# A change to a kernel

A Trainium2 kernel in raw Bass. Each change is traced through the code before it is run; then its result is given, and at the end why.

## The inputs

From the reference program:

~~~python
D_MODEL = 1024
BATCH = 1
SEQ = 256
DEPTH = 1
MEM_LEN = 256
D_MIX = D_MODEL
D_RWKV = D_MIX // 2
D_CONV = D_MIX - D_RWKV
RWKV_HEAD = 64
RWKV_HEADS = D_RWKV // RWKV_HEAD
CONV_WIDTH = 31
DECAY_LORA = 64
AAA_LORA = 64
MV_LORA = 32
GATE_LORA = 128
XA_HEADS = 4
XA_HEAD_DIM = D_MODEL // XA_HEADS
D_FF = -(-8 * D_MODEL // (3 * 256)) * 256
RMS_EPS = 1e-6
LN_EPS = 1e-5
GN_EPS = 64e-5
DECAY_SCALE = math.exp(-0.5)
N_RWKV_COLS = 3 * D_RWKV + DECAY_LORA + AAA_LORA + GATE_LORA
N_IN_FIRST = 2 * D_CONV + N_RWKV_COLS
N_IN_REST = N_IN_FIRST + MV_LORA
DEPTH_2 = 2
N_MIXERS = 2
N_A_LAYERS = (DEPTH_2 + N_MIXERS - 1) // N_MIXERS
N_B_LAYERS = DEPTH_2 // N_MIXERS
ATTN_HEAD_DIM = 128
ATTN_HEADS = D_MODEL // ATTN_HEAD_DIM
MOBA_BLOCK = 256
MOBA_TOPK = 3
Q_CHUNK = 128
ROPE_THETA = 10000.0
SSM_EXPAND = 2
SSM_D_INNER = SSM_EXPAND * D_MODEL
SSM_HEAD_DIM = 64
SSM_HEADS = SSM_D_INNER // SSM_HEAD_DIM
SSM_GROUPS = 8
SSM_HEADS_PER_GROUP = SSM_HEADS // SSM_GROUPS
def setup_inputs(seed=0):
    out = dict(first_inputs(seed))
    for name, value in second_inputs(seed + 1).items():
        if name != "x":
            out[name + "_2"] = value
    return out
def setup_inputs(seed=0):
    import zlib
    import numpy as np
    out = dict(_drawn_inputs(seed))
    spreads = {}
    factors = {'conv_ln_b': 3.551,
     'k_k': 7.281,
     'lnx_b': 4.956,
     'ffn1_norm_2': 3.38,
     'ffn2_norm_2': 3.835,
     'attn_q_norm_2': 8.0,
     'attn_k_norm_2': 8.0,
     'ssm_conv_b_2': 4.496,
     'ssm_norm_2': 8.103}
    for name, (base, spread) in spreads.items():
        noise = np.random.default_rng([zlib.crc32(name.encode()), seed]).standard_normal(out[name].shape)
        drawn = base * np.exp(spread * noise) if base else spread * noise
        out[name] = __import__('jax').numpy.asarray(drawn.astype(out[name].dtype))
    for name, factor in factors.items():
        out[name] = (out[name] * factor).astype(out[name].dtype)
    return out
~~~

## The kernel

This version passes the check below. Parts that the changes do not touch are left out, as marked.

~~~python
import math
from collections import namedtuple
from contextlib import ExitStack
import concourse.bass as bass
from concourse import mybir
F32 = mybir.dt.float32
F32R = mybir.dt.float32r
I32 = mybir.dt.int32
ALU = mybir.AluOpType
ACT = mybir.ActivationFunctionType
AX = mybir.AxisListType
P = 128
# ... lines 13 to 15 left out
KC = D // P
# ... lines 17 to 21 left out
G = 8
# ... lines 23 to 29 left out
FIRST = {}
_n = 0
for _name, _count in STREAM:
    FIRST[_name] = _n
# ... lines 34 to 40 left out
CCOLS = [("ident", 128), ("pair", 128), ("ones", 128), ("upper", 128), ("future", 128),
         ("s_lt_t", 64), ("s_le_t", 64), ("eye64", 64), ("off1T", 64), ("off", 384), ("inv_freq", 64), ("pair32", 32), ("spread", 128), ("rmask", 4), ("gsel", 8)]
# ... lines 43 to 51 left out
def build_program(nc, W, cols, rows, post_gains, consts, x_in, mem_in, pos_in, out):
    with ExitStack() as ctx:
# ... lines 54 to 60 left out
        h_hi = sb("h_hi", KC * T, F32R)[:].rearrange("p (c t) -> p c t", c=KC)
        h_lo = sb("h_lo", KC * T, F32R)[:].rearrange("p (c t) -> p c t", c=KC)
# ... lines 63 to 66 left out
        acs_hi, gsel = g_hi_t[0:64, 512:768], g_hi_t[0:64, 768:776]
        acs_mov = g_lo_t[0:64, :].rearrange("p (t r l) -> p t r l", t=TT, r=4)
# ... lines 69 to 82 left out
        ident_r, future_r = rounded[:, 0:P], rounded[:, P:2 * P]
        PS = ctx.enter_context(nc.psum_tensor("PS", [P, 8, 512], F32))
# ... lines 85 to 166 left out
        bcT = region(o, 4096).rearrange("p (c t) -> p c t", c=16); o += 4096
# ... lines 168 to 172 left out
        Btok = Btok_r.rearrange("p (g n) -> p g n", g=G)
        dtT, acs_parts = Btok_r[0:32, 0:T], Btok_r[0:64, T:2 * T]
        ctmp = xn_t[:].rearrange("p (q n) -> p q n", q=4)
        LT = xn_t[:, 0:1024].rearrange("p (q r l) -> p q r l", q=2, r=4)
        Wd = xn_t[:, 1024:2048].rearrange("p (q r l) -> p q r l", q=2, r=4)
# ... lines 178 to 187 left out
        dta2 = sm(128).rearrange("p (t h) -> p t h", t=TT)
        nacs, dec0, eacs = sm(64), sm(32), sm(32)
        cvar, cstd, crstd, bst, bag = sm(2), sm(2), sm(2), sm(12), sm(4)
        ymean, ynvar, ynstd, ynrstd = sm(16), sm(16), sm(16), sm(16)
        ysms, ysstd, ysr = sm(16), sm(16), sm(16)
        NAMES = ("half_done hi_ready lo_ready hT_hi g_mult g_hi_ready yf_ready yf_hi o_hi o_ready ysT_hi "
                 "conv1_ready rounded_ready warm_ready x_part y_first g_dx wdt_split dt_step acsT_step gain_loaded gain_read "
                 "params_loaded x_loaded mem_loaded pos_loaded out_stored dve_step ssq_ready ms_ready "
                 "std_ready xn_ready xT_ready hT_ready silu_ready act_ready yssq_ready yms_ready ystd_ready "
                 "zero_ready ka_ready bonus_ready   pad_ready pin_ready glu_ready q_mixed lora_ready wa_done g_done decay_ready a_ready g_ready "
                 "kmT_ready vm_ready kkraw_ready kksq_ready kksum_done kkmax_step bonus_in bonus_sum_done "
                 "ab_ready tok_done tok_ready gram_done gram_ready invq_done invq_ready invx_done inv_ready "
                 "at_done at_ready ru_done ru_ready u_done u_ready xa_done xa_ready gt_done gt_ready rt_done rt_ready z_done z_ready yc_done yc_ready ynvar_step  "
                 "yn_ready ynT_done yT_ready conv_ready convT_done cvar_step  cn_ready cnT_done "
                 "convY_ready score_done nmax_ready exp_ready prob_ready probT_done probT_ready o_done qT_ready "
                 "x1_loaded ssq_own y_half z_part consts_loaded sin_ready qk_normed  rows_loaded kk_used scan_done "
                 "invP_ready rk_ready g_sum qk_evac qk_sq qk_ms qk_std qk_roped qkT_done qkT_ready v_ready "
                 "trig_step        acs_done acs_ready decay2_done "
                 "diag_ready conv_mm conv_evac conv4_ready xbc_ready z_ready2 sT_done sT_ready g_cb g_lt g_w g_y g_st g_stready g_xdt g_xdec "
                 "g_yev ys_sq ys_ms ys_std ysn_ready ysT_done ysT_ready").split()
        S = namedtuple("Signals", NAMES)(*[sem(n) for n in NAMES])
        loaded = [sem(f"loaded{r}") for r in range(R)]
        def done(eng, name, slot, i=0):
            eng.wait_ge(S.half_done, LOOP * i + 2 * (FIRST[name] + slot) + 2)
        PE_TAPS = [(c, back) for c in (2, 3) for back in range(31)]
        TAP_GROUPS = [PE_TAPS[i:i + 4] for i in range(0, len(PE_TAPS), 4)]
# ... lines 214 to 219 stand in the diff
            return 4 + 2 * (b % 2) if b else 0
        block = ctx.enter_context(nc.Block())
        W3 = W.rearrange("s p (h n) -> s p h n", h=2)
        @block.gpsimd
        def _(pool):
            tt = nc.gpsimd.tensor_tensor
            c16 = lambda ap: ap.rearrange("p (s t) -> p s t", s=16)
            for k in range(3):
                if k:
                    pool.wait_ge(S.gain_read, k)
                else:
                    pool.wait_ge(S.pin_ready, 1)
                pool.dma_start(post_gain[:], post_gains[k:k + 1, :].broadcast_to([P, D])).then_inc(S.gain_loaded, 16)
                if k == 0:
                    pool.wait_ge(S.xT_ready, 4)
                    nc.gpsimd.memset(ones65, 0.0).then_inc(S.zero_ready, 1)
                    pool.wait_ge(S.zero_ready, 1)
                    nc.gpsimd.memset(c65(ones65)[:, :, 0:1], 1.0)
                    nc.gpsimd.memset(c65(dec65)[:, :, 0:1], 0.0)
                    nc.gpsimd.memset(c65(inv65)[:, :, 0:1], 0.0).then_inc(S.zero_ready, 1)
                    pool.wait_ge(S.kkraw_ready, 1)
                    tt(tmp, kk, kk, ALU.mult).then_inc(S.kksq_ready, 1)
                    pool.wait_ge(S.bonus_in, 1)
                    pool.wait_ge(S.scan_done, 1)
                    tt(c16(r_f), c16(r_f), Pc[:, :, 1:65], ALU.mult)
                    pool.wait_ge(S.invP_ready, 1)
                    tt(c16(k_f), c16(k_f), inv16, ALU.mult).then_inc(S.rk_ready, 1)
                    pool.wait_ge(S.kk_used, 1)
                    tt(c16(kk), c16(kk), Pc[:, :, 0:64], ALU.mult).then_inc(S.rk_ready, 1)
                    pool.wait_ge(S.pin_ready, 11)
                    tt(glu, glu, usig, ALU.mult).then_inc(S.glu_ready, 1)
                    pool.wait_ge(S.conv_ready, 1)
                    pool.wait_ge(S.conv_evac, 1)
                    pool.wait_ge(S.yc_done, 4)
                    pool.dma_start(MEM, mem_in.rearrange("(t p) d -> p t d", p=P)).then_inc(S.mem_loaded, 16)
            tr = trig.rearrange("p (s t f) -> p s t f", s=2, t=TT)
            pool.wait_ge(S.trig_step, 2)
            for q, src in enumerate((q_r, k_r)):
                s4 = src.rearrange("p (t h d) -> p t h d", t=TT, h=8)
                w2 = rt2.rearrange("p (t h d) -> p t h d", t=TT, h=8)
                pool.wait_ge(S.qk_normed, q + 1)
                if q:
                    pool.wait_ge(S.qk_roped, q)
                for t in range(TT):
                    sin = tr[:, 0, t, :].unsqueeze(1).broadcast_to([P, 8, 64])
                    tt(w2[:, t, :, 0:64], s4[:, t, :, 64:128], sin, ALU.mult)
                    last = tt(w2[:, t, :, 64:128], s4[:, t, :, 0:64], sin, ALU.mult)
                last.then_inc(S.sin_ready, 1)
            pool.wait_ge(S.rows_loaded, 16)
            pool.wait_ge(S.sT_ready, 10)
            pool.wait_ge(S.decay2_done, 2)
            r4 = lambda ap: ap.rearrange("p (r d) -> p r d", r=4)
            b4 = lambda ap: ap.unsqueeze(2).broadcast_to([P, 4, 64])
# ... lines 273 to 278 stand in the diff
                g, t = n // 2, n % 2
                b = n % 2
                gs = slice(g * 256, (g + 1) * 256)
                if n >= 2:
                    pool.wait_ge(S.g_y, n - 1)
                tt(r4(xdt[:, b, :]), r4(xtok[:, t, gs]), b4(dt_[:, t * 32 + 4 * g:t * 32 + 4 * g + 4]), ALU.mult)\
                    .then_inc(S.g_xdt, 1)
                if n >= 2:
                    pool.wait_ge(S.g_sum, n - 1)
                tt(r4(dx[:, b, :]), r4(xtok[:, t, gs]), b4(row("d_skip")[:, 4 * g:4 * g + 4]), ALU.mult)\
                    .then_inc(S.g_dx, 1)
                if n >= 2:
                    gate(n - 2)
            gate(2 * G - 2)
            gate(2 * G - 1)
        @block.sync
        def _(sp):
            for t in range(TT):
                sp.dma_start(X[:, t, :], x_in[t * P:(t + 1) * P, :]).then_inc((S.x_loaded, S.x1_loaded)[t], 16)
            for n in range(R):
                if n == 1:
                    sp.wait_ge(S.params_loaded, 16)
                sp.dma_start(raw[:, 2 * n:2 * n + 2, :], W3[n]).then_inc(loaded[n], 16)
            with sp.Fori(1, NSLOTS // R) as i:
                for r in range(R):
                    sp.wait_ge(S.lo_ready, i * (2 * R) + (2 * r + 2 - 2 * R))
# ... lines 305 to 313 left out
        def _(pe):
            mm = nc.tensor.matmul
# ... lines 316 to 326 left out
            def products(out, lhs, rhs, start, stop):
                mm(out, lhs[0], rhs[0], start=start, stop=False)
                mm(out, lhs[0], rhs[1], start=False, stop=False)
                return mm(out, lhs[1], rhs[0], start=False, stop=stop)
            def feat_half(n, bank, j, i=0, normed=None):
                pe.wait_ge(S.lo_ready, LOOP * i + n + 1)
                for c in range(KC):
# ... lines 334 to 336 left out
                    last = products(PS[:, bank, j * T:(j + 1) * T], (w_hi[:, n % H, cs], w_lo[:, n % H, cs]),
                                    (h_hi[:, c, :], h_lo[:, c, :]), c == 0, c == KC - 1)
# ... lines 339 to 351 left out
            def rows_last(n, his, los, bank, first=S.y_first, half=S.y_half):
                pe.wait_ge(S.lo_ready, n + 2)
                for t, hs_ in ((0, (0, 1)), (1, (0,)), (1, (1,))):
                    ts = slice(t * P, (t + 1) * P)
                    for j in range(2):
                        for h in hs_:
                            hs = slice(h * 512, (h + 1) * 512)
                            last = products(PS[:, bank + 2 * t + h, :], (his[j][:, ts], los[j][:, ts]),
                                            (w_hi[:, (n + j) % H, hs], w_lo[:, (n + j) % H, hs]), False, j == 1)
                        if t and hs_ == (1,):
                            last.then_inc(S.half_done, 1)
                    if t == 0:
                        last.then_inc(first, 1)
                    elif hs_ == (0,):
                        last.then_inc(half, 1)
            def rows_matrix(name, bank, n=4, first=0, normed=None, last_of_x=False):
                for j in range(2 * n):
                    if normed is not None:
                        pe.wait_ge(S.hT_ready, 8 * normed + j + 1)
                    if last_of_x and j == 2 * n - 2:
                        rows_last(2 * (FIRST[name] + first) + j, [h_hi[:, (j + q) % KC, :] for q in range(2)],
                                  [h_lo[:, (j + q) % KC, :] for q in range(2)], bank)
                        break
                    rows_half(2 * (FIRST[name] + first) + j, h_hi[:, j % KC, :], h_lo[:, j % KC, :], bank, j == 0,
                              j == 2 * n - 1)
            def ffn(f):
                k = [3, 4, 6, 7, 9][f]
                def gate_up(b, i=0, ii=0):
                    if b >= 2:
                        pe.wait_ge(S.act_ready, ii * 2 + (NB * f + b - 1))
                    feat_slot(ffn_half(f, "G", b), gate_bank(b), i, None if b else k)
                    feat_slot(ffn_half(f, "U", b), gate_bank(b) + 1, i)
                def down(b, i=0, ii=0):
                    pe.wait_ge(S.act_ready, ii * 2 + (NB * f + b + 1))
                    if b == NB - 1:
                        rows_last(ffn_half(f, "D", b), [g_hi[:, b % 2, j, :] for j in range(2)],
# ... lines 388 to 402 left out
            def attention(a, src_q, src_k, src_v, dtiles, first, causal):
                for h in range(4):
                    for t in range(TT):
                        keys = P if causal and t == 0 else T
                        out_ = PS[:, h, t * T:t * T + keys]
                        if causal:
                            mm(PS[:, h, t * T + t * P:t * T + (t + 1) * P], future_r, ident_r, start=True, stop=False)
# ... lines 410 to 412 left out
                        for q, ks in enumerate(parts):
                            for j in range(dtiles):
                                c = (first + h) * dtiles + j
                                last = mm(PS[:, h, t * T + ks.start:t * T + ks.stop], src_q[:, c, t * P:(t + 1) * P],
# ... lines 417 to 429 left out
                def output(h):
                    pe.wait_ge(S.probT_ready, 4 * a + h + 1)
                    for j in range(dtiles):
# ... lines 433 to 435 left out
                        for m in range(2):
                            t0 = m * P if causal else 0
                            last = mm(PS[:, o_ // 2, at + t0:at + T], src_v[:, m, c * P:(c + 1) * P],
# ... lines 439 to 449 left out
            for n in range(11):
# ... lines 451 to 453 left out
                if n == 2:
                    pe.wait_ge(S.lora_ready, 3)
                    for q, rows_ in enumerate((slice(0, 64), slice(64, 128))):
                        for c in range(4):
                            at = PAT["wa_up"][0] + c * P
                            last = mm(PS[:, 4 + 2 * q + c // 2, c % 2 * T:(c % 2 + 1) * T], ptab[rows_, at:at + P],
                                      Q[rows_, 12, :], start=True, stop=True)
                    last.then_inc(S.wa_done, 1)
                if n == 4:
                    pe.wait_ge(S.a_ready, 1)
                    for c in range(4):
                        last = mm(PS[:, 6 + c // 2, c % 2 * T:(c % 2 + 1) * T], pc("g_up", c * P, P), Q[:, 13, :],
# ... lines 466 to 468 left out
                    for c in range(4):
                        last = mm(PS[32 * c:32 * c + 32, 4, 0:T], cn("pair32"), tmp[:, c * T:(c + 1) * T], start=True,
                                  stop=True)
                    last.then_inc(S.kksum_done, 1)
                if n == 6:
                    pe.wait_ge(S.kkmax_step, 3)
                    pe.wait_ge(S.g_ready, 1)
                    for c in range(4):
                        rows_ = slice(32 * c, 32 * c + 32)
                        last = mm(PS[:, 4 + c, 0:T], cn("spread")[rows_, :], tmp[rows_, 0:T], start=True, stop=True)
                    last.then_inc(S.kkmax_step, 1)
                if n == 8:
                    pe.wait_ge(S.bonus_in, 1)
                    pe.wait_ge(S.kk_used, 1)
                    for c in range(2):
                        last = mm(PS[:, 4 + c, :], cn("pair"), tmpb[:, c * 512:(c + 1) * 512], start=True, stop=True)
# ... lines 485 to 507 left out
            def gram(bank, lhs, rhs, t, at=0):
                for h, ch, c, hp, cp, tok in chunks(t):
                    last = mm(PS[cp:cp + 64, bank + h % 2, at + c * 64:at + (c + 1) * 64],
# ... lines 511 to 513 left out
            def blockmul(bank, lhs, rhs, t):
                for h, ch, c, hp, cp, tok in chunks(t):
                    last = mm(PS[cp:cp + 64, bank, h * 64:(h + 1) * 64], lhs[cp:cp + 64, h * 64:(h + 1) * 64],
# ... lines 517 to 528 left out
            def conv_taps(k):
# ... lines 530 to 534 left out
                for i, (c, back) in enumerate(TAP_GROUPS[k]):
                    last = mm(PS[:, 7, (c - 2) * T + back:(c - 1) * T], diag[k % 2][:, i, :],
# ... lines 537 to 563 left out
            def state_kv(t):
                for c, cs in enumerate(pairs):
                    for g in range(2 * t, min(2 * t + 2, NCK - 1)):
                        mm(PS[:, 4 + g, cs], K_t[half(g), t, cs], V_t[half(g), t, cs], start=c == 0, stop=False)
            def state_bu(g):
                for c, cs in enumerate(pairs):
                    last = mm(PS[:, 4 + g, cs], B_t[half(g), g // 2, cs], U0[half(g), g // 2, cs], start=False,
# ... lines 571 to 573 left out
            def state_gz(g):
                pe.wait_ge(S.z_ready, g)
                pe.wait_ge(S.gt_ready, g)
                for c, cs in enumerate(pairs):
                    last = mm(PS[:, 4 + g, cs], GT[:, g - 1, c, :], Zs[g - 1][:, c, :], start=False, stop=c == 3)
                last.then_inc(S.z_done, 1)
            def carry(g, bank):
                for c, cs in enumerate(pairs):
                    mm(PS[:, bank, cs], ident, ident, start=True, stop=False)
                    last = mm(PS[:, bank, cs], XA[half(g), g // 2, cs], B_t[half(g), g // 2, cs], start=False, stop=True)
                last.then_inc(S.gt_done, 1)
            def reads(t, bank):
                for h, ch, c, hp, cp, tok in chunks(t):
                    at = t * T + c * 64
                    last = mm(PS[hp:hp + 64, bank + ch, at:at + 64], XA[cp:cp + 64, t, h * 64:(h + 1) * 64],
# ... lines 589 to 591 left out
            def rows_own(t):
                for h in range(8):
                    hs = slice(h * 64, (h + 1) * 64)
                    for lhs, rhs in ((RKTs[t], V_t), (RBTs[t], U0)):
                        for ch in range(2):
                            cp = 64 * ch
                            last = mm(PS[cp:cp + 64, Y_BANK[2 * t + ch], hs], lhs[cp:cp + 64, hs],
# ... lines 599 to 602 left out
            def rows_carried(g):
                t, cp = g // 2, 64 * (g % 2)
                for c, cs in enumerate(pairs):
                    last = mm(PS[cp:cp + 64, Y_BANK[g], cs], RT[:, t * 512 + c * P + cp:t * 512 + c * P + cp + 64],
# ... lines 607 to 647 left out
            def mixed_rows(js):
                for j in js:
                    pe.wait_ge(S.yf_ready, [1, 1, 1, 1, 2, 2, 3, 3][j])
                    rows_half(2 * FIRST["w_out"] + j, h_hi[:, j, :], h_lo[:, j, :], 0, j == 0, False)
# ... lines 652 to 661 left out
            rows_last(2 * FIRST["w_out"] + 6, [h_hi[:, j, :] for j in (6, 7)], [h_lo[:, j, :] for j in (6, 7)], 0)
# ... lines 663 to 714 left out
            for n in range(16):
# ... lines 716 to 718 left out
                if n == 0:
                    pe.wait_ge(S.wdt_split, 2)
                    for c in range(KC):
                        cs = slice(c * 32, (c + 1) * 32)
                        last = products(PS[0:32, 3, 0:T], (wdt_hi[:, cs], wdt_lo[:, cs]), (h_hi[:, c, :], h_lo[:, c, :]),
# ... lines 724 to 730 left out
                if n == 5:
                    pe.wait_ge(S.dt_step, 7)
                    for t in range(TT):
                        mm(PS[:, 2, t * 32:(t + 1) * 32], cn("upper"), dta[:, t, :], start=True, stop=True)
                    mm(PS[:, 2, 64:96], cn("ones"), dta[:, 0, :], start=True, stop=True).then_inc(S.acs_done, 1)
                    for t in range(TT):
                        last = mm(PS[0:64, 3, t * P:(t + 1) * P], dta2[:, t, :], cn("upper"), start=True, stop=True)
                    last.then_inc(S.acsT_step, 1)
            def to_tokens(ns):
                for n in ns:
                    if n < 4:
                        pe.wait_ge(S.xbc_ready, 32)
                    else:
                        pe.wait_ge(S.sT_ready, n - 3)
                    for q in range(4):
                        if n < 8:
                            src = xsT[:, n % 4 * 4 + q, n // 4 * P:(n // 4 + 1) * P]
                        else:
                            src = bcT[:, (n - 8) * 4 + q, 0:P]
                        last = nc.tensor.transpose(PS[:, 4 + n % 4, q * P:(q + 1) * P], src, ident)
                    last.then_inc(S.sT_done, 1)
            pe.wait_ge(S.acs_ready, 1)
            pe.wait_ge(S.acsT_step, 4)
            rows_matrix("z", 0)
            to_tokens(range(4))
            pe.wait_ge(S.z_ready2, 4)
# ... lines 757 to 778 stand in the diff
                if t == 0:
                    pe.wait_ge(S.g_xdec, g + 1)
                    if g >= 1:
                        pe.wait_ge(S.g_stready, g)
                    mm(PS[:, 6, 0:256], Btok[:, g, :], xdec[:, g % 2, :], start=True, stop=True).then_inc(S.g_st, 1)
                else:
# ... lines 785 to 790 stand in the diff
                if n >= 2:
                    pe.wait_ge(S.g_sum, n - 1)
                for r in range(4):
# ... lines 794 to 802 stand in the diff
                pe.wait_ge(S.ysn_ready, 2 * n + 2)
                for j in range(2):
                    for t in range(TT):
                        c = 2 * n + j
                        last = nc.tensor.transpose(PS[:, n % 4, j * T + t * P:j * T + (t + 1) * P],
                                                   y_s[:, t, c * P:(c + 1) * P], ident)
                last.then_inc(S.ysT_done, 1)
            for n in range(4):
                out_transposes(n)
            for n in range(8):
                pe.wait_ge(S.ysT_ready, 2 * n + 2)
                if n == 7:
                    rows_last(2 * (FIRST["ssm_out"] + n), [h_hi[:, j, :] for j in (6, 7)],
                              [h_lo[:, j, :] for j in (6, 7)], 4)
                    break
                for j in range(2):
                    c = (2 * n + j) % KC
                    rows_half(2 * (FIRST["ssm_out"] + n) + j, h_hi[:, c, :], h_lo[:, c, :], 4, n == 0 and j == 0, False)
                if n < 4:
                    out_transposes(n + 4)
            norm(9)
            ffn(4)
        @block.scalar
        def _(act):
            A = nc.scalar.activation
            cursor = [0]
            def split(last, i=0):
                while cursor[0] <= min(last, 2 * NSLOTS - 1):
                    n = cursor[0]
                    if n % 2 == 0:
                        act.wait_ge(loaded[n // 2 % R], i * (16 * LOOP // 2 // R) + 16 * (n // 2 // R + 1))
                    if n >= H:
                        act.wait_ge(S.half_done, LOOP * i + n - H + 1)
                    A(w_hi[:, n % H, :], raw[:, n % (2 * R), :], ACT.Copy).then_inc(S.hi_ready, 1)
                    cursor[0] += 1
# ... lines 838 to 842 left out
            def stats(k, src=X, parts=0):
# ... lines 844 to 849 left out
                A(std[:, 0:1], ssq[:, 0:1], ACT.Sqrt, bias=eps, scale=1.0 / D).then_inc(S.std_ready, 1)
# ... lines 851 to 860 left out
                A(std[:, 1:2], ssq[:, 2:3], ACT.Sqrt, bias=ms[:, 1:2], scale=1.0 / D).then_inc(S.std_ready, 1)
            def to_h(k):
                for c in range(KC):
# ... lines 864 to 866 left out
                    A(h_hi[:, c, :], PS[:, 4 + c % 4, c // 4 * T:(c // 4 + 1) * T], ACT.Copy, scale=pc("gain", 8 * k + c))\
# ... lines 868 to 873 left out
            def ysquare(k, bank, name, slot):
# ... lines 875 to 878 left out
                A(ystd[:, 0:1], yssq[:, 0:1], ACT.Sqrt, bias=eps, scale=1.0 / D).then_inc(S.ystd_ready, 1)
# ... lines 880 to 885 left out
                A(ystd[:, 1:2], yssq[:, 2:3], ACT.Sqrt, bias=yms[:, 1:2], scale=1.0 / D).then_inc(S.ystd_ready, 1)
            def ffn(f):
                def silu(b, i=0, ii=0):
                    n = ffn_half(f, "G", b)
# ... lines 890 to 911 left out
            def attention(a, scale, causal):
                def exps(h):
                    act.wait_ge(S.nmax_ready, 4 * a + h + 1)
                    for t in range(TT):
                        keys, s = (P if causal and t == 0 else T), 2 * h + t
                        last = A(prob[:, s, 0:keys], PS[:, h, t * T:t * T + keys], ACT.Exp, bias=nmax[:, s:s + 1],
# ... lines 918 to 931 left out
            act.dma_start(rtab[:], rows.broadcast_to([P, NR_])).then_inc(S.rows_loaded, 16)
# ... lines 933 to 941 left out
            for n in range(11):
# ... lines 943 to 956 left out
                if n == 2:
# ... lines 958 to 962 left out
                    for c in range(4):
                        A(decay[:, c * T:(c + 1) * T], PS[:, 4 + c // 2, c % 2 * T:(c % 2 + 1) * T], ACT.Sigmoid,
                          bias=pc("w0", c))
                    for c in range(4):
                        last = A(a_f[:, c * T:(c + 1) * T], PS[:, 6 + c // 2, c % 2 * T:(c % 2 + 1) * T], ACT.Sigmoid,
                                 bias=pc("a0", c))
                    last.then_inc(S.a_ready, 1)
                    act.wait_ge(S.a_ready, 1)
                    for c in range(4):
                        last = A(tmpb[:, c * T:(c + 1) * T], a_f[:, c * T:(c + 1) * T], ACT.Identity,
                                 bias=ka_rest[:, c:c + 1], scale=pc("k_a", c))
                    last.then_inc(S.ka_ready, 1)
                    A(inv16, decay.rearrange("p (s t) -> p s t", s=16), ACT.Exp, scale=DECAY)
                    A(c65(dec65)[:, :, 1:65], decay.rearrange("p (s t) -> p s t", s=16), ACT.Exp, scale=-DECAY)                        .then_inc(S.decay_ready, 1)
# ... lines 977 to 1011 left out
            for c in (2, 3):
                last = A(conv[:, c * T:(c + 1) * T], PS[:, 7, (c - 2) * T:(c - 1) * T], ACT.Identity, bias=pc("conv_b", c))
# ... lines 1014 to 1024 left out
            for c in range(4):
                A(YF[:, c, :], PS[:, 6 + c // 2, c % 2 * T:(c % 2 + 1) * T], ACT.Silu, bias=pc("ln_b", c),
                  scale=pc("ln_g", c)).then_inc(S.convY_ready, 1)
            act.wait_ge(S.convY_ready, 4)
            A(h_hi[:, 0:4, :], YF[:, 0:4, :], ACT.Copy).then_inc(S.yf_hi, 1)
# ... lines 1030 to 1032 left out
            for n in range(2):
                cs = slice(4 + 2 * n, 6 + 2 * n)
                act.wait_ge(S.yT_ready, n + 1)
                A(h_hi[:, cs, :], YF[:, cs, :], ACT.Copy).then_inc(S.yf_hi, 1)
# ... lines 1037 to 1060 left out
            def outputs(a, first, banks):
                for n in range(banks):
                    act.wait_ge(S.o_done, [0, 4, 6][a] + n + 1)
                    A(h_hi[:, first + 2 * n:first + 2 * n + 2, :], PS[:, n, :].rearrange("p (c t) -> p c t", c=2),
# ... lines 1065 to 1103 left out
            def conv_silu(c):
                act.wait_ge(S.conv4_ready, c + 1)
                dst = (xsT if c < 16 else bcT)[:, c % 16, :]
                A(dst, ctmp[:, c // 2 % 4, c % 2 * T:(c % 2 + 1) * T], ACT.Silu).then_inc(S.xbc_ready, 1)
            for n in range(16):
                when_done("xbc", n)
                if n >= 4:
                    act.wait_ge(S.xbc_ready, 2 * n - 6)
                for j in range(2):
                    c = 2 * n + j
                    A(ctmp[:, n % 4, j * T:(j + 1) * T], PS[:, xbc_bank(n), j * T:(j + 1) * T], ACT.Identity,
                      bias=pc("sconv_b", c), scale=pc("sconv_w", 3 * 32 + c)).then_inc(S.conv1_ready, 1)
                if n == 0:
                    act.wait_ge(S.dt_step, 1)
                    A(dtT, PS[0:32, 3, 0:T], ACT.Copy).then_inc(S.dt_step, 1)
                if n == 6:
                    act.wait_ge(S.acsT_step, 1)
                    A(gsel, ctab[0:64, CAT["gsel"][0]:CAT["gsel"][0] + 8], ACT.Copy)
                    A(acs_hi, PS[0:64, 3, 0:T], ACT.Copy).then_inc(S.acsT_step, 1)
                if n == 2:
                    act.wait_ge(S.dt_step, 4)
                    act.wait_ge(S.rows_loaded, 16)
                    A(aexp, row("a_log"), ACT.Exp)
                    A(dte, dte, ACT.Exp, scale=-1.0).then_inc(S.dt_step, 1)
                    act.wait_ge(S.dt_step, 5)
                    A(dte, dte, ACT.Ln, bias=1.0).then_inc(S.dt_step, 1)
                if n:
                    conv_silu(2 * n - 2)
                    conv_silu(2 * n - 1)
            conv_silu(30)
# ... lines 1134 to 1140 stand in the diff
                for b in range(4):
                    if half and b == 2:
                        act.wait_ge(S.z_part, 2)
                    if half and b == 3:
                        done(act, "z", 7)
                    at = half * 1024 + b % 2 * 512
                    A(z_s[:, b // 2, at:at + 512], PS[:, b, :], ACT.Silu).then_inc(S.z_ready2, 1)
            def tokens_in(ns):
                for n in ns:
                    act.wait_ge(S.sT_done, n + 1)
                    if n < 8:
                        dst = xtok[:, n // 4, n % 4 * 512:(n % 4 + 1) * 512]
                    else:
                        dst = Btok[:, (n - 8) * 4:(n - 7) * 4, :].rearrange("p g n -> p (g n)")
                    A(dst, PS[:, 4 + n % 4, :], ACT.Copy).then_inc(S.sT_ready, 1)
# ... lines 1156 to 1169 stand in the diff
                if n >= 1:
                    act.wait_ge(S.ys_sq, n)
# ... lines 1172 to 1186 stand in the diff
                        act.wait_ge(S.g_y, n - 2)
                    A(stT[:, g % 2, :], PS[:, 6, 0:256], ACT.Copy).then_inc(S.g_stready, 1)
                if n >= 3:
                    gated_square(n - 3)
                if n in (4, 8):
                    split(2 * FIRST["ssm_out"] + n // 4 + 1)
                if n == G + 3:
                    act.wait_ge(S.ys_ms, 1)
                    A(ysstd[:, 0:G], ysms[:, 0:G], ACT.Sqrt).then_inc(S.ys_std, 1)
            for n in range(2 * G - 3, 2 * G):
                gated_square(n)
            split(2 * FIRST["ssm_out"] + 3)
            for c in range(16):
                if c == KC:
                    act.wait_ge(S.ys_ms, 2)
                    A(ysstd[:, G:2 * G], ysms[:, G:2 * G], ACT.Sqrt).then_inc(S.ys_std, 1)
                act.wait_ge(S.ysT_done, c // 2 + 1)
                if c >= KC:
                    split(2 * FIRST["ssm_out"] + c - KC + 4)
                    act.wait_ge(S.half_done, 2 * FIRST["ssm_out"] + c - KC + 1)
                A(h_hi[:, c % KC, :], PS[:, c // 2 % 4, c % 2 * T:(c % 2 + 1) * T], ACT.Copy,
                  scale=pc("ssm_norm", c)).then_inc(S.ysT_hi, 1)
            warm_sqrt()
            split(2 * FIRST["ssm_out"] + 17)
            norm(9, ("ssm_out", 7))
            ffn(4)
        @block.vector
        def _(dve):
# ... lines 1215 to 1221 left out
            def split(last, i=0):
                while cursor[0] <= min(last, 2 * NSLOTS - 1):
                    n = cursor[0]
                    dve.wait_ge(S.hi_ready, LOOP * i + n + 1)
                    v.tensor_tensor(w_lo[:, n % H, :], raw[:, n % (2 * R), :], w_hi[:, n % H, :].bitcast(F32),
                                    ALU.subtract).then_inc(S.lo_ready, 1)
                    cursor[0] += 1
# ... lines 1229 to 1243 left out
            def to_h(k):
                for c in range(KC):
                    dve.wait_ge(S.hT_hi, 8 * k + c + 1)
                    v.scalar_tensor_tensor(h_lo[:, c, :], PS[:, 4 + c % 4, c // 4 * T:(c // 4 + 1) * T],
                                           pc("gain", 8 * k + c), h_hi[:, c, :].bitcast(F32), ALU.mult, ALU.subtract)\
# ... lines 1249 to 1309 left out
            def ffn(f):
                def hidden(b, i=0, ii=0):
                    n = ffn_half(f, "G", b)
# ... lines 1313 to 1372 left out
            v.tensor_copy(ident_r, ident)
            v.tensor_copy(future_r, cn("future")).then_inc(S.rounded_ready, 1)
# ... lines 1375 to 1426 left out
            b8 = lambda m: m.unsqueeze(1).broadcast_to([P, 8, 64])
# ... lines 1428 to 1445 left out
            for t in range(TT):
# ... lines 1447 to 1450 left out
                m24 = lambda m: m.unsqueeze(1).unsqueeze(1).broadcast_to([P, 2, 4, 64])
# ... lines 1452 to 1482 left out
            def carry(g, bank):
                dve.wait_ge(S.gt_done, g)
                v.tensor_tensor(GT[:, g - 1, :, :], PS[:, bank, :].rearrange("p (c d) -> p c d", c=4),
                                cn("pair").unsqueeze(1).broadcast_to([P, 4, P]), ALU.mult).then_inc(S.gt_ready, 1)
# ... lines 1487 to 1506 left out
            b8h = lambda s_, t: s_[:, 8 * t:8 * t + 8].unsqueeze(2).broadcast_to([P, 8, 64])
# ... lines 1508 to 1529 left out
            def yf_low(n):
                cs = [slice(0, 4), slice(4, 6), slice(6, 8)][n]
                dve.wait_ge(S.yf_hi, n + 1)
                v.tensor_tensor(h_lo[:, cs, :], YF[:, cs, :], h_hi[:, cs, :].bitcast(F32), ALU.subtract)\
# ... lines 1534 to 1563 left out
            def outputs(a, first, banks):
                for n in range(banks):
                    dve.wait_ge(S.o_hi, [0, 4, 6][a] + n + 1)
                    cs = slice(first + 2 * n, first + 2 * n + 2)
                    v.tensor_tensor(h_lo[:, cs, :], PS[:, n, :].rearrange("p (c t) -> p c t", c=2),
                                    h_hi[:, cs, :].bitcast(F32), ALU.subtract).then_inc(S.o_ready, 1)
# ... lines 1570 to 1589 left out
            for q, (src, gain) in enumerate(((q_r, "q_gain"), (k_r, "k_gain"))):
# ... lines 1591 to 1594 left out
                step(v.tensor_tensor(hd(src), hd(src), qkr[:, qs].unsqueeze(2).broadcast_to([P, 16, 128]), ALU.mult))
                v.tensor_tensor(hd(src), hd(src), row(gain).unsqueeze(1).broadcast_to([P, 16, 128]), ALU.mult)\
# ... lines 1597 to 1600 left out
                for t in range(TT):
                    cos = tr[:, 1, t, :].unsqueeze(1).broadcast_to([P, 8, 64])
# ... lines 1603 to 1625 left out
            for c in range(32):
# ... lines 1627 to 1638 left out
                                                      ALU.mult)
                    step(last)
                    for q in range(2):
                        last = v.tensor_copy(dta2[:, :, q * 32:(q + 1) * 32], dta)
                    last.then_inc(S.dt_step, 1)
                if c == 14:
                    dve.wait_ge(S.acs_done, 1)
                    step(v.tensor_scalar(nacs, PS[:, 2, 0:64], -1.0, None, ALU.mult))
                    v.tensor_tensor(dec0, nacs[:, 0:32], PS[:, 2, 64:96], ALU.add).then_inc(S.acs_ready, 1)
                if c == 18:
                    dve.wait_ge(S.acsT_step, 2)
                    v.tensor_copy(acs_parts[0:32, :], acs_hi[0:32, :].bitcast(F32))
                    step(v.tensor_tensor(acs_parts[32:64, :], PS[32:64, 3, 0:T], acs_hi[32:64, :].bitcast(F32),
                                         ALU.subtract))
                    for t in range(TT):
                        v.tensor_tensor(acs_mov[:, t, :, :],
                                        acs_parts[:, t * P:(t + 1) * P].unsqueeze(1).broadcast_to([64, 4, P]),
                                        ctab[0:64, CAT["rmask"][0]:CAT["rmask"][0] + 4].unsqueeze(2)
                                        .broadcast_to([64, 4, P]), ALU.mult).then_inc(S.acsT_step, 1)
                if c % 2 == 0:
                    when_done("xbc", c // 2)
                dve.wait_ge(S.conv1_ready, c // 2 * 2 + 2)
                ps = PS[:, xbc_bank(c // 2), c % 2 * T:(c % 2 + 1) * T]
                dst = ctmp[:, c // 2 % 4, c % 2 * T:(c % 2 + 1) * T]
                for back in (1, 2):
                    step(v.scalar_tensor_tensor(dst[:, back:T], ps[:, 0:T - back], pc("sconv_w", (3 - back) * 32 + c),
# ... lines 1665 to 1671 stand in the diff
            b4 = lambda ap: ap.unsqueeze(2).broadcast_to([P, 4, 64])
            def finish(n):
                g, t, b = n // 2, n % 2, n % 2
                gs = slice(g * 256, (g + 1) * 256)
                y = y_s[:, t, gs]
                dve.wait_ge(S.g_y, n + 1)
                dve.wait_ge(S.g_dx, n + 1)
                last = v.tensor_tensor(y, dx[:, b, :], PS[:, 4 + b, 0:256], ALU.add)
                if t:
                    step(last)
                    step(v.tensor_tensor(r4(dx[:, b, :]), r4(PS[:, 7, 0:256]), b4(eacs[:, 4 * g:4 * g + 4]), ALU.mult))
                    last = v.tensor_tensor(y, y, dx[:, b, :], ALU.add)
                last.then_inc(S.g_sum, 1)
            def group_means(half):
                dve.wait_ge(S.ys_sq, G * (half + 1))
                ms_ = ysms[:, G * half:G * (half + 1)]
                v.tensor_scalar(ms_, ms_, 1.0 / 256, 1e-6, ALU.mult, ALU.add).then_inc(S.ys_ms, 1)
            def group_scales(half):
                dve.wait_ge(S.ys_std, half + 1)
                step(v.reciprocal(ysr[:, G * half:G * (half + 1)], ysstd[:, G * half:G * (half + 1)]))
                for n in range(G * half, G * (half + 1)):
                    y = y_s[:, n % 2, n // 2 * 256:(n // 2 + 1) * 256]
                    v.tensor_scalar(y, y, ysr[:, n:n + 1], None, ALU.mult).then_inc(S.ysn_ready, 1)
            for n in range(2 * G):
                b = n % 2
                if n >= 2:
                    dve.wait_ge(S.g_y, n - 1)
                dve.wait_ge(S.g_lt, n + 1)
                if b == 0:
# ... lines 1701 to 1708 stand in the diff
                    split(2 * FIRST["ssm_out"] + n // 4 + 1)
                if n == G + 3:
                    group_means(0)
                if n == G + 4:
                    group_scales(0)
            finish(2 * G - 1)
            split(2 * FIRST["ssm_out"] + 3)
            for c in range(16):
                if c == KC:
                    group_means(1)
                    group_scales(1)
                if c >= KC:
                    split(2 * FIRST["ssm_out"] + c - KC + 4)
                dve.wait_ge(S.ysT_hi, c // 2 * 2 + 2)
                v.scalar_tensor_tensor(h_lo[:, c % KC, :], PS[:, c // 2 % 4, c % 2 * T:(c % 2 + 1) * T],
                                       pc("ssm_norm", c), h_hi[:, c % KC, :].bitcast(F32), ALU.mult, ALU.subtract)\
                    .then_inc(S.ysT_ready, 1)
            residual(4, 1.0, "ssm_out", 7)
            norm(9, ("ssm_out", 7))
            ffn(4)
            residual(0, 0.5, "ffn4", 32)
def constants():
    import numpy as np
    c = np.zeros((P, NC_), np.float32)
    def put(name, value):
        at, width = CAT[name]
# ... lines 1735 to 1751 left out
    put("gsel", (head // 4 == np.arange(8)[None, :]) & (np.arange(P)[:, None] < 64))
    put("pair32", i // HD == np.arange(32)[None, :])
    put("spread", i % 32 == j // HD)
    put("inv_freq", np.broadcast_to(np.float32(10000.0) ** (-np.arange(64, dtype=np.float32) / np.float32(64)), (P, 64)))
# ... lines 1756 to 1814 left out
~~~

## The check

Each version is built for the chip and then run in the instruction-level simulator with its race detector on. The run must end, and the outputs must be finite and agree with the reference within bounds. A version can fail by a data race, a semaphore race, a deadlock, NaN or inf, wrong values, a read of memory that it has not written, or a refusal by the build. The simulator fills memory that was never written with NaN and refuses most reads of bytes that still belong to an earlier tile. The race detector takes semaphore waits and drains, with what follows from them, as order. Queue order serves between TensorE's matmuls and transposes, except in the row-tile case below; on another engine it does not order a compute instruction's write after an earlier compute instruction's read, whatever the distance. It also counts as data races, when nothing orders them, two engines on one PSUM bank and 32-partition quadrant, reads included; two matmuls from different row tiles of one tiling mode into one bank and quadrant; and two Pool instructions in which different Q7 cores both read or both write the same 16 partitions, the cores being counted from each operand's start partition. A wait on an engine's compute instruction covers its earlier compute instructions. Most reads of SBUF or PSUM bytes last written under another tensor's name are refused, padding included.

## Change 1, to the kernel above

~~~diff
--- before.py
+++ after.py
@@ -214,6 +214,10 @@
         def ffn_half(f, kind, b):
             at = {"G": 3 * b - 1 if b else 0, "U": 3 * b if b else 1, "D": 3 * b + 4 if b < NB - 1 else 32}[kind]
             return 2 * (FIRST[f"ffn{f}"] + at)
+        def lt_bank(n):
+            return 2 * (n % 2) if n >= 2 else 6 + n
+        def cb_ps(n):
+            return PS[:, 2 * (n % 2) + 1, 0:P] if n >= 2 else PS[:, 5, n * P:(n + 1) * P]
         def xbc_bank(n):
             return 4 + n % 4 if n else 2
         def gate_bank(b):
@@ -273,6 +277,8 @@
             def gate(n):
                 g, t = n // 2, n % 2
                 y = y_s[:, t, g * 256:(g + 1) * 256]
+                if n == 0:
+                    pool.wait_ge(S.z_ready2, 8)
                 pool.wait_ge(S.g_sum, n + 1)
                 tt(y, y, z_s[:, t, g * 256:(g + 1) * 256], ALU.mult).then_inc(S.g_yev, 1)
             for n in range(2 * G):
@@ -757,22 +763,20 @@
             z_half = 2 * (FIRST["z"] + 4)
             for j in range(6):
                 rows_half(z_half + j, h_hi[:, j, :], h_lo[:, j, :], 0, j == 0, False)
+                if j == 1:
+                    to_tokens(range(4, 8))
                 if j == 3:
-                    to_tokens(range(4, 8))
-            to_tokens(range(8, 10))
-            rows_last(z_half + 6, [h_hi[:, j, :] for j in (6, 7)], [h_lo[:, j, :] for j in (6, 7)], 0, S.z_part, S.z_part)
-            pe.wait_ge(S.sT_ready, 10)
-            pe.wait_ge(S.acsT_step, 4)
+                    to_tokens(range(8, 10))
             def front(n):
                 g, t, b = n // 2, n % 2, n % 2
                 if n >= 2:
                     pe.wait_ge(S.g_lt, n - 1)
                     pe.wait_ge(S.g_w, n - 1)
-                if n < 2:
-                    pe.wait_ge(S.z_ready2, 6 + 2 * n)
-                mm(PS[:, 2 * b, :], ident_r, future_r.unsqueeze(1).broadcast_to([P, 4, P]), start=True, stop=False)
-                mm(PS[:, 2 * b, :], gsel[:, g:g + 1].broadcast_to([64, P]), acs_mov[:, t, :, :], start=False, stop=True)
-                mm(PS[:, 2 * b + 1, 0:P], bcT[:, g, t * P:(t + 1) * P], bcT[:, 8 + g, t * P:(t + 1) * P],
+                if n in (2, 3):
+                    pe.wait_ge(S.z_ready2, 2 + 2 * n)
+                mm(PS[:, lt_bank(n), :], ident_r, future_r.unsqueeze(1).broadcast_to([P, 4, P]), start=True, stop=False)
+                mm(PS[:, lt_bank(n), :], gsel[:, g:g + 1].broadcast_to([64, P]), acs_mov[:, t, :, :], start=False, stop=True)
+                mm(cb_ps(n), bcT[:, g, t * P:(t + 1) * P], bcT[:, 8 + g, t * P:(t + 1) * P],
                    start=True, stop=True).then_inc(S.g_cb, 1)
             def back(n):
                 g, t, b = n // 2, n % 2, n % 2
@@ -785,6 +789,8 @@
                     pe.wait_ge(S.g_stready, g + 1)
                     if g >= 1:
                         pe.wait_ge(S.g_sum, n - 1)
+                    else:
+                        pe.wait_ge(S.g_lt, 2)
                     mm(PS[:, 7, 0:256], bcT[:, 8 + g, P:T], stT[:, g % 2, :], start=True, stop=True)
                 pe.wait_ge(S.g_w, n + 1)
                 pe.wait_ge(S.g_xdt, n + 1)
@@ -794,9 +800,12 @@
                     last = mm(PS[:, 4 + b, r * 64:(r + 1) * 64], Wd[:, b, r, :], xdt[:, b, r * 64:(r + 1) * 64],
                               start=True, stop=True)
                 last.then_inc(S.g_y, 1)
+            pe.wait_ge(S.sT_ready, 10)
             front(0)
+            front(1)
+            rows_last(z_half + 6, [h_hi[:, j, :] for j in (6, 7)], [h_lo[:, j, :] for j in (6, 7)], 0, S.z_part, S.z_part)
             for n in range(2 * G):
-                if n + 1 < 2 * G:
+                if 0 < n < 2 * G - 1:
                     front(n + 1)
                 back(n)
             def out_transposes(n):
@@ -1134,7 +1143,6 @@
             conv_silu(31)
             def z_gate(half):
                 if half:
-                    split(2 * (FIRST["z"] + 7) + 3)
                     act.wait_ge(S.z_part, 1)
                 else:
                     when_done("z", 3)
@@ -1156,14 +1164,28 @@
             z_gate(0)
             tokens_in(range(4))
             act.wait_ge(S.acsT_step, 4)
+            split(2 * (FIRST["z"] + 5) + 1)
+            tokens_in(range(4, 8))
+            split(2 * (FIRST["z"] + 6) + 1)
+            tokens_in(range(8, 10))
             split(2 * (FIRST["z"] + 7) + 1)
-            tokens_in(range(4, 8))
-            split(2 * (FIRST["z"] + 7) + 3)
-            tokens_in(range(8, 10))
-            z_gate(1)
             act.wait_ge(S.acs_ready, 1)
             A(dec0, dec0, ACT.Exp).then_inc(S.decay2_done, 1)
             A(eacs, nacs[:, 32:64], ACT.Exp, scale=-1.0).then_inc(S.decay2_done, 1)
+            def decays(n):
+                g, t, b = n // 2, n % 2, n % 2
+                act.wait_ge(S.g_cb, n + 1)
+                if n >= 2:
+                    act.wait_ge(S.g_w, n - 1)
+                for r in range(4):
+                    h = 4 * g + r
+                    last = A(LT[:, b, r, :], PS[:, lt_bank(n), r * P:(r + 1) * P], ACT.Exp,
+                             bias=nacs[:, t * 32 + h:t * 32 + h + 1])
+                last.then_inc(S.g_lt, 1)
+            decays(0)
+            decays(1)
+            split(2 * (FIRST["z"] + 7) + 3)
+            z_gate(1)
             def gated_square(n):
                 g, t = n // 2, n % 2
                 act.wait_ge(S.g_yev, n + 1)
@@ -1172,15 +1194,9 @@
                 A(junk, y_s[:, t, g * 256:(g + 1) * 256], ACT.Square, accum_out=ysms[:, n:n + 1])\
                     .then_inc(S.ys_sq, 1)
             for n in range(2 * G):
-                g, t, b = n // 2, n % 2, n % 2
-                act.wait_ge(S.g_cb, n + 1)
+                g, t = n // 2, n % 2
                 if n >= 2:
-                    act.wait_ge(S.g_w, n - 1)
-                for r in range(4):
-                    h = 4 * g + r
-                    last = A(LT[:, b, r, :], PS[:, 2 * b, r * P:(r + 1) * P], ACT.Exp,
-                             bias=nacs[:, t * 32 + h:t * 32 + h + 1])
-                last.then_inc(S.g_lt, 1)
+                    decays(n)
                 if t == 0:
                     act.wait_ge(S.g_st, g + 1)
                     if g >= 2:
@@ -1665,7 +1681,7 @@
                                                 dst[:, back:T], ALU.mult, ALU.add))
                 v.scalar_tensor_tensor(dst[:, 3:T], ps[:, 0:T - 3], pc("sconv_w", c), dst[:, 3:T], ALU.mult,
                                        ALU.add).then_inc(S.conv4_ready, 1)
-            split(2 * (FIRST["z"] + 8) + 1)
+            split(2 * (FIRST["z"] + 7) + 1)
             dve.wait_ge(S.sT_ready, 10)
             dve.wait_ge(S.decay2_done, 2)
             r4 = lambda ap: ap.rearrange("p (r d) -> p r d", r=4)
@@ -1701,8 +1717,10 @@
                     dve.wait_ge(S.g_xdt, n + 1)
                     v.tensor_tensor(r4(xdec[:, n // 2 % 2, :]), r4(xdt[:, b, :]),
                                     b4(dec0[:, 2 * n:2 * n + 4]), ALU.mult).then_inc(S.g_xdec, 1)
-                v.tensor_tensor(Wd[:, b, :, :], LT[:, b, :, :], PS[:, 2 * b + 1, 0:P].unsqueeze(1).broadcast_to([P, 4, P]),
+                v.tensor_tensor(Wd[:, b, :, :], LT[:, b, :, :], cb_ps(n).unsqueeze(1).broadcast_to([P, 4, P]),
                                 ALU.mult).then_inc(S.g_w, 1)
+                if n == 1:
+                    split(2 * (FIRST["z"] + 8) + 1)
                 if n >= 1:
                     finish(n - 1)
                 if n in (4, 8):
~~~

### Trace

1. Hunks in order.
 - Helpers: `lt_bank` gives banks 6, 7 for n = 0, 1, then 0 and 2. `cb_ps` gives bank 5 columns 0:128 and 128:256 for n = 0, 1, then banks 1 and 3.
 - Pool `gate(0)`: adds a wait on z_ready2 >= 8.
 - PE z loop: `to_tokens(4..7)` now follows j = 1 and `to_tokens(8, 9)` follows j = 3. `rows_last` and the second acsT_step wait leave this spot. `front` uses the helpers, and its z_ready2 wait moves to n = 2, 3.
 - PE `back`: adds a g_lt >= 2 wait for g = 0 before bank 7.
 - PE sequence: sT_ready 10, front(0), front(1), rows_last, then the loop with front(n+1) for n = 1..14.
 - ACT: a split leaves `z_gate`. Splits interleave with tokens_in, `decays` is factored out, and decays(0), decays(1) precede z_gate(1).
 - DVE: the first split ends two halves earlier, `cb_ps(n)` is the Wd operand, and the rest of the split comes after Wd(1).

2. Helpers, middle and last trips. For n = 2: LT bank 0, CB bank 1. For n = 3: banks 2 and 3. For n = 15: banks 2 and 3. These equal the old `2*b` and `2*b+1`. The CB output is `[P, 128]` fp32, and `cb_ps(1)` ends at column 256 of 512, so it fits one bank. DVE takes a single PSUM input with LT in SBUF, which is legal.

3. Does start=True of CB(1) damage CB(0) in bank 5? The Trainium skill's PSUM page says that first_mm clears bits and not data, and each CB is one matmul with start and stop. The value of CB(0) survives; this closes for values.

4. z loop and ring order. Can the moved transposes deadlock? Number the z halves locally 8..15 for the second half. ACT now does split to 11, tokens 4..7, split to 13, tokens 8..9, split to 15. PE runs halves 8 and 9 and then needs only `sT_ready >= n - 3` for tokens 4..7, that is 1..4 from tokens_in(0..3). PE halves 10 and 11 need split to 11, which ACT issues before tokens_in(4..7). Halves 12 and 13 need split to 13, issued before tokens_in(8, 9). `rows_last` needs lo_ready through half 15, which ACT issues before decays and DVE covers in `split(2 * (FIRST["z"] + 7) + 1)` ahead of its sT_ready wait. The value of H is left out. With H = 4, half 15 on ACT needs halves through 11 done, which is j = 3. The old order, with split to 15 ahead of the transposes after j = 3, fits that value. No cycle shows.

5. Transposes into banks 4..7. Token tile 8 goes to bank 4 after sT_ready 5, and tile 9 to bank 5 after sT_ready 6. z halves accumulate in banks 0..3, so the interleaving touches other banks. front(0) follows `pe.wait_ge(S.sT_ready, 10)`, so ACT's copies from banks 5, 6 and 7 are complete before the PE writes there. Closed.

6. acs_mov and gsel. The removed `acsT_step, 4` wait has an earlier twin on PE before `rows_matrix("z", 0)`. Closed.

7. LT over ctmp. `LT` and `ctmp` share xn_t, and decays(0) writes LT earlier than before. ACT waits for g_cb 1, which follows PE's `to_tokens` wait `xbc_ready, 32`. That covers every Silu read of ctmp. nacs is covered by `act.wait_ge(S.acs_ready, 1)` before the decays. Closed.

8. Bank 6: LT(0), then the state. back(0) writes `PS[:, 6, 0:256]` after `g_xdec, 1`. DVE increments that after `g_lt, 1`, so ACT's Exp reads of bank 6 are finished. Closed.

9. Bank 7: LT(1), then back(1). The new `pe.wait_ge(S.g_lt, 2)` covers ACT's read of bank 7. Closed.

10. Bank 5: back(1) writes `PS[:, 5, ...]` after `pe.wait_ge(S.g_w, n + 1)` = 2, so both DVE reads of CB are done. back(0) writes bank 4, whose token copy is covered by sT_ready 10. Closed.

11. Bank 5 between front(1) and Wd(0). PE issues, with no wait between the two fronts:
 - front(0): banks 6, 6, then `PS[:, 5, 0:128]`, g_cb becomes 1.
 - front(1): banks 7, 7, then `PS[:, 5, 128:256]`, g_cb becomes 2. Its conditions `n >= 2` and `n in (2, 3)` are both false.
 ACT decays(0) waits `g_cb, 1` and raises g_lt to 1. DVE at n = 0 waits `g_lt, 1` and `g_xdt, 1`, then reads `cb_ps(0)` = bank 5, all 128 partitions. Is front(1)'s write to bank 5 ordered against that read?

12. Candidate orders, one by one.
 - g_lt 1 carries g_cb 1 only, which is front(0). decays(1) waits for g_cb 2, but it raises g_lt to 2, and DVE asks for 2 only at n = 1.
 - g_xdt 1 comes from Pool, whose waits are rows_loaded, sT_ready 10 and decay2_done 2. ACT raises all of the latter before decays(0), with no wait on front(1).
 - DVE's own `sT_ready, 10` and `decay2_done, 2` likewise come from ACT with no wait on front(1).
 - DVE's split to local half 15 waits on hi_ready for halves ACT splits before decays(0). ACT's half_done waits there concern ring slots freed by earlier halves; a half_done from rows_last follows front(1) but belongs to halves 14 and 15, not to a slot freed for half 15.
 - In the other direction, PE waits for g_w nowhere before front(1), so the read is not forced ahead of the write either.
 Nothing orders the two.

13. Do disjoint columns excuse it? The Trainium skill's PSUM page states that two engines on one bank and quadrant collide even at disjoint columns, and the check counts that as a data race. Both accesses span all four quadrants of bank 5. In the old code CB(0) sat in bank 1 and CB(1) in bank 3, so this pairing did not exist. In time, the PE write probably lands while ACT runs its four Exps, but the detector takes only waits and drains as order.

14. Remaining places.
 - front(2) writes banks 0 and 1 after z_ready2 6, which covers z reads b = 0, 1 of the second half. front(3) waits for 8 and covers banks 2 and 3.
 - `gate(0)` waits for z_ready2 8, so z_s is complete; it is met by z_gate(1), which needs only z_part and the end of rows_last.
 - rows_last precedes back(0), which waits on DVE and Pool work that does not need z_gate(1). DVE's later split to half 17 follows ACT's split to 17, issued after decays(1). No cycle.
 - Wd(1) reads bank 5 after g_lt 2, hence after CB(1).

15. Weighing: one fault stands. PE's CB(1) write and DVE's Wd(0) read share bank 5 and no wait orders them. Values, deadlock and legality close elsewhere. The forecast is that the race detector stops the run with a PSUM bank conflict between front(1) and Wd(0).

Verdict before the run: it fails with a data race (chance of passing: 6 in 100).

### Result

The version failed with a data race.

~~~text
PsumBankConflict: PSUM bank conflict (core 0): DVE READ(PS) and the earlier PE WRITE(PS) both use PSUM bank 5, partitions 0-31, and nothing orders them: the earlier instruction is PE instruction #9181 and engine DVE is only synchronized with PE instructions through #9178.
Prior Instruction I-7241 :  PE Matmult out=[dt.float32@PS_set+2688:[[4096, 128], [1, 128]]] in=[dt.float32@arena_set+6272:[[20500, 128], [1, 128]], dt.float32@arena_set+4224:[[20500, 128], [1, 128]]] start_tensor_calc=True stop_tensor_calc=True tile_size=(128, 128) tile_position=(0, 0)  update:S[g_cb]++1
Current Instruction I-12534 : DVE TensorTensor out=[dt.float32@x_normed_set+1024:[[2048, 128], [1, 512]]] in=[dt.float32@x_normed_set:[[2048, 128], [1, 512]], dt.float32@PS_set+2560:[[4096, 128], [0, 4], [1, 128]]] op=AluOpType.mult  update:S[g_w]++1
~~~

## Trying a fix

Steps 11 to 13 already found this fault. PE instruction #9181 is `front(1)`'s matmul into bank 5 from `PS_set+2688`, and #9178 is the last of `front(0)`. The DVE read at `PS_set+2560` is `cb_ps(0)` in Wd(0), which needs a wait for g_cb 2.

~~~diff
--- before.py
+++ after.py
@@ -1714,4 +1714,6 @@
                     dve.wait_ge(S.g_y, n - 1)
                 dve.wait_ge(S.g_lt, n + 1)
+                if n == 0:
+                    dve.wait_ge(S.g_cb, 2)
                 if b == 0:
                     dve.wait_ge(S.g_xdt, n + 1)
~~~

The wait places Wd(0) after CB(1). The next bank 5 write, in `back(1)`, already waits for g_w 2. `front(1)` waits for nothing from DVE, so no cycle arises, and the third g_cb increment follows the second in PE order and also needs g_w 1. The remaining risk is a second fault hidden behind this one, in the left-out ring code or the moved z gate; the printed waits there look complete. Chance of passing: 88 in 100.

The patched version passed the check.

The run confirms that the added wait for g_cb 2 closes the conflict and that the conflict hid no second fault in this check; the patched version was not run on a chip. The patch cures the fault: Wd(0) now reads bank 5 after both CB writes. It gives up the freedom of Wd(0) to start while `front(1)` runs, and keeps the rest of the change. The read does not strictly need this wait: the other order, with the CB matmul of `front(1)` waiting for g_w 1, would meet the rule too, but it was not run.

## Why change 1 failed

Two engines may not use one PSUM bank and quadrant unordered, even at disjoint columns; the rule comes from the check's statement and the Trainium skill's PSUM page. Before the change, separate banks for the two CB products protected these lines. A chip would be harmed if the two accesses met in time; the page reports error 1004 and wrong reads. Whether they would meet is not run.

The trace in hindsight. The forecast was right. Steps 11 to 13 decided it, with the right pair, bank and missing wait. The message settles step 12: neither the splits nor Pool's g_xdt ordered front(1). Step 4's ring count rests on the value of H, which is left out; the patched version settles that no deadlock follows from the order of halves in the check, since its edit leaves that order alone. Step 13's guess on timing, "probably lands while ACT runs its four Exps", stays not run.

To carry over. When a change moves the outputs of two PE matmuls into one PSUM bank, check that another engine's read of the first and the write of the second are ordered, in either direction; separate columns do not help within a bank and quadrant.
